# A change to a kernel

A Trainium2 kernel in raw Bass. Each change is traced through the code before it is run; then its result is given, and at the end why.

## The inputs

From the reference program:

~~~python
D_MODEL = 2048
BATCH = 1
SEQ = 512
DEPTH = 2
DEC_BATCH = 8
DEC_SEQ = 1
PAST_LEN = 512
PAGE_SIZE = 128
N_A = DEPTH // 2
N_B = DEPTH - N_A
D_POOL = D_MODEL
POOL_WINDOWS = (2, 4, 8, 16)
N_POOL_GROUPS = len(POOL_WINDOWS)
POOL_GROUP = D_POOL // N_POOL_GROUPS
POOL_BUF = max(POOL_WINDOWS) - 1
HEAD_DIM = 128
N_HEADS = D_MODEL // HEAD_DIM
N_KV = 4
GROUP_REP = N_HEADS // N_KV
D_ATT = N_HEADS * HEAD_DIM
D_KV = N_KV * HEAD_DIM
N_BRANCH = 3
CMP_LEN = 32
CMP_STRIDE = 16
SLC_BLOCK = 64
N_SEL = 8
WINDOW = 512
N_BUCKETS = 32
MAX_DISTANCE = 128
Q_BLOCK = 32
RMS_EPS = 1e-6
SCALE = HEAD_DIM ** -0.5
NEG_INF = -1e30
FORCE_SCORE = 1e9
kernel_name = 'yoco_pool_nsa_decode_step'
~~~

The reference program's inputs, by name, type and shape:

~~~text
x_prompt: float32 [1, 512, 2048]
x_sample: float32 [8, 1, 2048]
state_pool: float32 [1, 8, 15, 2048]
cache_k_cmp: float32 [40, 128, 4, 128]
cache_v_cmp: float32 [40, 128, 4, 128]
cache_k_slc: float32 [40, 128, 4, 128]
cache_v_slc: float32 [40, 128, 4, 128]
state_k_win: float32 [8, 512, 4, 128]
state_v_win: float32 [8, 512, 4, 128]
page_table: int32 [8, 4]
c_prompt: float32 [1, 2048]
c_sample: float32 [8, 2048]
g_norm: float32 [2, 2048]
w_ada: float32 [2, 2048, 6144]
b_ada: float32 [2, 6144]
w_in_a: float32 [1, 2048, 4096]
w_grp: float32 [1, 4, 512, 512]
pool_scale: float32 [1, 2048]
w_out_a: float32 [1, 2048, 2048]
g_kv: float32 [2048]
w_kv: float32 [2048, 3072]
pe_k: float32 [32, 128]
w_ck1: float32 [4096, 128]
w_ck2: float32 [128, 128]
pe_v: float32 [32, 128]
w_cv1: float32 [4096, 128]
w_cv2: float32 [128, 128]
rel_bias: float32 [32, 16]
w_in_b: float32 [1, 2048, 8240]
w_out_b: float32 [1, 2048, 2048]
g_final: float32 [2048]
~~~

## The kernel

This version passes the check below. Parts that the changes do not touch are left out, as marked.

~~~python
from contextlib import ExitStack
import numpy as np
import concourse.bass as bass
from concourse import mybir
F32 = mybir.dt.float32
F32R = mybir.dt.float32r
I32 = mybir.dt.int32
ALU = mybir.AluOpType
ACT = mybir.ActivationFunctionType
AX = mybir.AxisListType
P = 128
DM = 2048
KT = DM // P
TP, TS = 512, 8
T = TP + TS
HT = T // 2
NT = TP // P
ML = 48
NC = 9
NH, NKV, REP, HD = 16, 4, 4, 128
NBR = 3
PB = 15
WINDOWS = (2, 4, 8, 16)
NCMP = 31
CL, CS_ = 32, 16
NPG = 4
# ... lines 27 to 68 left out
def wait(eng, sem, value):
    if not (isinstance(value, int) and value <= 0):
        eng.wait_ge(sem, value)
class Own:
    def __init__(self, eng, sem):
        self.eng, self.sem, self.base, self.n = eng, sem, 0, 0
# ... lines 75 to 78 left out
    def turn(self, i, body):
        if isinstance(i, int) and i == 0:
            self.start = self.base + self.n
            self.base, self.n = self.start, 0
            body(i)
            self.per = self.n
            self.base, self.n = self.start + self.per, 0
        else:
            self.base, self.n = self.start + i * self.per, 0
            body(i)
            assert self.n == self.per
    def ended(self, turns):
        self.base, self.n = self.start + turns * self.per, 0
def looped(eng, own, turns, body, head=1, tail=0):
    for i in range(head):
        own.turn(i, body)
    if turns > head + tail:
        with eng.Fori(head, turns - tail) as i:
            own.turn(i, body)
    for i in range(turns - tail, turns):
        own.turn(i, body)
    own.ended(turns)
Q_U, Q_Z, Q_MIX, Q_OA, Q_KV, Q_G, Q_H, Q_OB = 0, 8, 16, 18, 26, 38, 39, 71
D_U, D_Z, D_MIX, D_OA, D_KV, D_G, D_H, D_OB = 0, 8, 16, 24, 32, 44, 45, 77
Q_END = 79
N_SEC, SEC = 6, 32
# ... lines 105 to 122 left out
def build(nc, ins, outs):
    A = ins
    (y_prompt, y_sample, pool_p, k_cmp_p, v_cmp_p, k_slc_p, v_slc_p, k_win_p, v_win_p,
     pool_s, k_cmp_s, v_cmp_s, k_slc_s, v_slc_s, k_win_s, v_win_s) = outs
    with ExitStack() as ctx:
        def sem(name):
            return ctx.enter_context(nc.semaphore(name))
# ... lines 130 to 147 left out
        PTAB = place("page_tab", [1, 32], I32)
# ... lines 149 to 152 left out
        Y = place("y", [P, KT, T])
        x_at = cursor[0]
        X = place("x", [P, KT, T])
# ... lines 156 to 181 left out
        CSILE = [None, place("c_hidden_early1", [P, NKV * NCMP])]
# ... lines 183 to 186 left out
        PGE = [place(f"pages_early{i}", [P, NPG, 512]) for i in range(2)]
        cursor[0] = BASE + 4 * 4096
        RTE = [place(f"rows_T_early{i}", [P, NKV, TP]) for i in range(2)]
        assert cursor[0] == BASE + 8 * 4096
        cursor[0] = y_at
        W1E = [place(f"w_c1_early{i}", [P, CL, P]) for i in range(2)]
        CSILE[0] = place("c_hidden_early0", [P, NKV * NCMP])
# ... lines 194 to 202 left out
        RMS = nc.alloc_sbuf_tensor_at("rms", [P, T], F32, offset=cursor[0] - T * 4)
        c_norm_end = cursor[0]
        RSTD = nc.alloc_sbuf_tensor_at("rstd", [P, T], F32, offset=(END - 2112) // 32 * 32)
# ... lines 206 to 210 left out
        PHI = [place("pooled_hi0", [P, 4, T], F32R)]
# ... lines 212 to 235 left out
        VCS = nc.alloc_sbuf_tensor_at("vc_sample", [NKV * NCMP, TS, P], F32, offset=c_at)
# ... lines 237 to 245 left out
        RT_T = [place(f"rows_T{i}", [P, NKV, TP]) for i in range(2)]
# ... lines 247 to 252 left out
        BH = place("bias_heads", [P, 2, 512])
# ... lines 254 to 257 left out
        QS = place("q_heads", [P, 2, TP])
        BC = place("bias_cmp", [NCMP, 2, TP])
        VCG = place("vc_group", [NCMP, P])
        GT = place("gate_rows", [P, NT, 48])
        assert cursor[0] <= c_norm_end, (cursor[0], c_norm_end)
        cursor[0] = keep_end
# ... lines 264 to 270 stand in the diff
        QPAD = [place(f"q_one_sample{i}", [P, NKV, 32]) for i in range(2)]
        KN = [place(f"k_new{i}", [P, NKV]) for i in range(2)]
        KCB = [place(f"kc_one_sample{i}", [P, NKV * NCMP]) for i in range(2)]
# ... lines 274 to 278 left out
        SD = [place(f"scores_sample{i}", [P, 513]) for i in range(2)]
        SC = place("scores_cmp", [P, NCMP])
# ... lines 281 to 288 left out
        OM = place("o_sample_tmp", [P, NH, TS])
# ... lines 290 to 301 left out
        def bank(name):
            return ctx.enter_context(nc.psum_tensor(name, [P, 512], F32))
        D = [bank(f"acc{i}") for i in range(4)]
        S = [bank(f"work{i}") for i in range(3)]
        O = bank("out_acc")
        g_scr = dram("g_scr", (NH, 2 * GLEN))
        b_scr = dram("b_scr", (NH, P, 512))
        c_scr = dram("c_scr", (NH, NCMP, TP))
        x_scr = dram("x_scr", (P, KT * T))
        vc_scr = dram("vc_scr", (NCMP, NKV * P))
        kcs_scr = dram("kcs_scr", (TS, P, NKV * NCMP))
        vcs_scr = dram("vcs_scr", (TS, NKV * NCMP, P))
        gd_scr = dram("gd_scr", (NBR, P))
# ... lines 315 to 320 left out
        a_used = sem("ada_used")
# ... lines 322 to 324 left out
        w_used = sem("w_used")
        first_done = sem("first_tile_done")
        acc_free = sem("acc_free")
# ... lines 328 to 355 left out
        s_uo = sem("u_rows_out")
        s_ps = sem("prefix_sums")
        s_pooled = sem("pooled_ready")
        s_pooled_s = sem("pooled_samples_ready")
        s_x0 = sem("x_first_out")
        s_x1 = sem("x_first_back")
        s_ph = sem("pooled_hi_ready")
        s_pl = sem("pooled_split")
        kv_copied = sem("kv_tiles_copied")
        kv_tr = sem("kv_turned")
        tm_ready = sem("token_rows_ready")
# ... lines 367 to 369 left out
        s_cw1 = [sem(f"compress_weights_in{i}") for i in range(2)]
        s_cwp = [sem(f"compress_weights_prompt_in{i}") for i in range(2)]
        s_co = [[sem(f"compressed_out{kv}{i}") for i in range(2)] for kv in range(2)]
        s_cin = [sem(f"compressed_in{kv}") for kv in range(2)]
        s_pt = sem("page_table_in")
# ... lines 375 to 379 left out
        cw1 = sem("hidden_done")
# ... lines 381 to 383 left out
        s_vcp = sem("vc_prompt_out")
# ... lines 385 to 388 left out
        s_gd = sem("gates_sample_out")
        hd_in = sem("head_data_in")
# ... lines 391 to 428 left out
        def flat(ap):
            return ap.rearrange("p a n -> p (a n)")
# ... lines 431 to 438 left out
        def _(sp):
            o = Own(sp, own["pe"])
            def load(q, j, src, n=256):
                wait(sp, lo_ready, 4 * q + j - 3)
                sp.dma_start(RAW[j][:, :, 0:n], src).then_inc(raw_full[j], 16)
# ... lines 444 to 449 left out
            def ada_load(n):
                s, half, k, b, _ = ada_tile_at(n)
                wait(sp, a_used, n + 1 - (RING0 if n < N_FIRST else RING))
                src = A["w_ada"][s // 3][P * k:P * k + P, DM * (s % 3):DM * (s % 3) + DM]
                src = src.rearrange("p (g h n) -> p g h n", g=4, h=2)[:, :, half, :]
                sp.dma_start(ADA[b][:, :, :], src).then_inc(a_full[b], 16)
            def page_loads(pg, i, b, free, value, cache):
                page = [sp.value_load(PTAB[0:1, bass.ds(b * NPG + t, 1)], min_val=0, max_val=cache.shape[0] - 1) for t in range(NPG)]
                wait(sp, free, value)
                for t in range(NPG):
# ... lines 460 to 470 stand in the diff
                ada_load(n)
            page_set(2)
            sp.wait_ge(s_t, 2)
# ... lines 474 to 482 left out
            sp.wait_ge(ctr, 64)
# ... lines 484 to 514 left out
            def state_load(i, b, state):
                src = state.rearrange("b (t p) g d -> b p t (g d)", p=P)
                src = src[bass.ds(b, 1)] if not isinstance(b, int) else src[b:b + 1]
# ... lines 518 to 529 left out
            for br in range(2):
                def vals(i, br=br):
                    for s in range(4):
                        b = 4 * i + s
                        m = 8 * br + b
                        if isinstance(m, int) and m < 4:
                            sp.wait_ge(ctr, 64 + 4 * (13 + m))
                        if br == 0:
                            page_loads(PG, s, b, pv, m - 3, A["cache_v_slc"])
                        else:
                            sp.wait_ge(pv, m - 3)
# ... lines 541 to 543 left out
            for t in range(5):
                for n in (10 + t, 15 + t):
                    sp.wait_ge(yn_ready[n % 2], n // 2 + 1)
                rows = P if t < NT else TS
                dst = y_prompt[0, t * P:(t + 1) * P] if t < NT else y_sample[:, 0]
                sp.dma_start(dst, YN[t][0:rows, :]).then_inc(yn_out, 16)
            sp.wait_ge(yn_out, 80)
        @block.gpsimd
# ... lines 552 to 558 stand in the diff
                                     A["g_final"].rearrange("(o n) -> o n", o=1), A["pool_scale"])):
                pool.dma_start(VEC[KT * v:KT * v + KT, :], src.rearrange("o (k p) -> (o k) p", p=P)).then_inc(s_rows, 16)
            pool.dma_start(BROW[:, :], A["b_ada"].rearrange("l (k p) -> (l k) p", p=P)).then_inc(s_rows, 16)
            for i, n in enumerate("kv"):
                pool.dma_start(W2[i][:, :], A[f"w_c{n}2"]).then_inc(s_cw, 16)
                pool.dma_start(PE_[i][:, :], A[f"pe_{n}"]).then_inc(s_cw, 16)
            pool.dma_start(RELA[0:32, :], A["rel_bias"]).then_inc(s_rel, 16)
            pool.dma_start(ONEH[:, :], A["onehots"]).then_inc(s_rel, 16)
            nc.gpsimd.memset(CTF[:, :, :], 0.0).then_inc(s_cz, 1)
            nc.gpsimd.memset(PEZ[:, :, :, :], 0.0).then_inc(s_cz, 1)
            def x_rows(t):
                if t >= 2:
                    pool.wait_ge(s_t, 2 + 4 * (t - 1))
                src = A["x_prompt"][0][t * P:(t + 1) * P] if t < NT else A["x_sample"].rearrange("b s d -> (b s) d")
                pool.dma_start(XN[t % 2][0:src.shape[0], :], src).then_inc(s_x[t % 2], 16)
            def apply(a):
                l = a
                for k in range(KT):
                    pool.wait_ge(tn_ready, KT * a + k + 1)
                    wait(pool, h_ready, 2 * KT * a + k - 2)
# ... lines 579 to 581 left out
            def compressed_out(n):
                b, kv = divmod(n, 2)
                pool.wait_ge(cout, n + 1)
                if kv == 0:
                    pool.dma_start(kcs_scr[b], KCT[b % 2][:, :]).then_inc(s_co[0][b % 2], 16)
                else:
                    pool.dma_start(vcs_scr[b], VCT[b % 2][:, :]).then_inc(s_co[1][b % 2], 16)
# ... lines 589 to 595 stand in the diff
                    pool.wait_ge(s_te, 2 + 20 + 6)
                    pool.dma_start(g_scr, GROW[:, :]).then_inc(s_gscr, 16)
                compressed_out(n)
            pool.wait_ge(s_gscr, 16)
# ... lines 600 to 606 stand in the diff
            pool.wait_ge(s_ute, 4)
            pool.dma_start(pool_p[0, 0], UT[0:PB, :]).then_inc(s_uo, 16)
            pool.dma_start(pool_s[0][:, PB - 1, :], UT[PB:PB + TS, :]).then_inc(s_uo, 16)
            for i in range(2):
                o(nc.gpsimd.memset(PAD[i][:, 0:16], 0.0))
            for g, w in enumerate(WINDOWS):
                for k in range(4 * g, 4 * g + 4):
# ... lines 614 to 616 left out
                    src, step = 0, 2
                    while step < w:
                        o(nc.gpsimd.tensor_tensor(PAD[1 - src][:, 16:16 + TP], PAD[src][:, 16:16 + TP], PAD[src][:, 16 - step:16 + TP - step], ALU.add))
                        src, step = 1 - src, 2 * step
                    s_ = PAD[src]
                    o(nc.gpsimd.tensor_tensor(s_[:, 16:32], s_[:, 16:32], CON[:, C_CNT + 16 * g:C_CNT + 16 * g + 16], ALU.mult))
                    o(nc.gpsimd.tensor_scalar(s_[:, 32:16 + TP], s_[:, 32:16 + TP], 1.0 / w, None, ALU.mult))
                    last = nc.gpsimd.tensor_tensor(u, s_[:, 16:16 + TP], u, ALU.subtract)
                    if k < 4 * g + 3:
                        o(last)
                last.then_inc(s_pooled, 1)
                pool.wait_ge(s_pooled, g + 1)
            pool.wait_ge(s_x0, 16)
# ... lines 630 to 637 stand in the diff
                                   allow_slow_non_contiguous=True).then_inc(s_bds, 16)
            pool.dma_start(c_scr, bass.AP(tensor=g_scr.tensor, offset=GLEN + 481, ap=[[2 * GLEN, NH], [-16, NCMP], [1, TP]])).then_inc(s_bscr, 16)
            pool.dma_start(pool_s[0][:, 0:PB - 1, :], A["state_pool"][0][:, 1:PB, :]).then_inc(s_copy, 16)
            for n in range(NH // 4):
                pool.wait_ge(w_used, 4 * Q_OA + 8 + 4 * n)
                pool.dma_start(b_scr[4 * n:4 * n + 4], bass.AP(tensor=g_scr.tensor, offset=4 * n * 2 * GLEN + P,
                                                               ap=[[2 * GLEN, 4], [-1, P], [1, 512]])).then_inc(s_bscr, 16)
            def kv_rows(i):
                for t in range(5):
                    n = 5 * i + t
# ... lines 648 to 653 stand in the diff
                    pool.dma_start(dst, TM[n % 4][0:rows, :]).then_inc(tm_out[n % 4], 16)
            pool.wait_ge(h_ready, 2 * KT)
            pool.dma_start(x_scr, flat(X[:, :, :])).then_inc(s_xs, 16)
# ... lines 657 to 661 left out
            pool.dma_start(vc_scr, VCP[:, :, :].rearrange("p g d -> p (g d)")).then_inc(s_vcp, 16)
            for kv in range(2):
                for i in range(2):
# ... lines 665 to 683 stand in the diff
                gd = lambda w: w.rearrange("(t p) (g d) -> g p t d", p=P, d=P)
                for br, v in enumerate((kv_out_p[3], kv_out_p[5])):
# ... lines 686 to 697 stand in the diff
                    if u < 2:
                        last = nc.gpsimd.tensor_tensor(
# ... lines 700 to 710 left out
            pool.wait_ge(w_used, 4 * Q_OB)
            nc.gpsimd.memset(PX[:, :], 0.0)
            nc.gpsimd.memset(ZERO[:, :], 0.0).then_inc(s_dm, 1)
            pool.dma_start(GD[:, :], bass.AP(tensor=gd_scr.tensor, offset=0, ap=[[1, P], [P, NBR]]),
                           allow_slow_non_contiguous=True).then_inc(s_bd, 16)
# ... lines 716 to 747 left out
        def _(act):
            o = Own(act, own["act"])
            def hi(q, j):
                act.wait_ge(raw_full[j], 16 * (q + 1))
                wait(act, w_used, 4 * q + j - 1)
                n = P if isinstance(q, int) and q == Q_G else 256
                nc.scalar.activation(HI[j % 2][:, :, 0:n], RAW[j][:, :, 0:n], ACT.Copy).then_inc(hi_ready, 1)
# ... lines 755 to 767 left out
            def rms(r):
                act.wait_ge(stat_done, r + 1)
                bank, to = (S, RMS) if r else (D, RSTD)
# ... lines 771 to 774 left out
            def hidden(n, kv, out, bank=2):
                act.wait_ge(cw1, n + 1)
                wait(act, cw2, n - 1)
                nc.scalar.activation(out[kv][:, :], (S[2] if bank == 2 else D[3])[:, 0:NKV * NCMP], ACT.Silu, bias=PEC[:, kv:kv + 1]).then_inc(csr, 1)
            def pages_out(n, slot, used=None):
                if used is None:
                    wait(act, cw1, n - 1)
                else:
                    act.wait_ge(dsc, used)
                for g in (1, 3):
                    act.wait_ge(ctr, 4 * n + g + 1)
                    if used is None:
                        nc.scalar.activation(RTE[slot][:, g, :].rearrange("p (l n) -> p l n", l=CS_),
                                             S[1][:, :].rearrange("p (n l) -> p l n", l=CS_), ACT.Copy).then_inc(ctre[1], 1)
                    else:
                        nc.scalar.activation(RT_T[slot][:, g, :], S[1][:, :], ACT.Copy).then_inc(ctre[1], 1)
            pages_out(0, 0)
            act.wait_ge(s_rows, 16 * 8)
            nc.scalar.activation(CSIL[:, :], CROW[:, :], ACT.Silu).then_inc(s_csil, 1)
            for n in range(15):
# ... lines 795 to 801 stand in the diff
                    squares(0, i)
                if n == 8:
# ... lines 804 to 808 left out
            def apply(a):
                l = (0, 1, None)[a]
                for k in range(KT + 1):
                    if k < KT:
                        act.wait_ge(tn_ready, KT * a + k + 1)
                        if a == 2:
                            nc.scalar.activation(X[:, k, :], TN[k % 2][:, :], ACT.Copy, scale=vec(3, k)).then_inc(hf_ready, 1)
# ... lines 816 to 818 left out
                        wait(act, h_ready, 2 * KT * a + k - 2)
                        nc.scalar.activation(HF[k % 3][:, 0:TP], TN[k % 2][:, 0:TP], ACT.Identity,
                                             scale=AMOD[:, l, k, 0:1], bias=MODT[:, ML * l + k, 0:1]).then_inc(hf_ready, 1)
                    if k and a < 2:
# ... lines 823 to 833 stand in the diff
                        hidden(17, 1, CSILP, 3)
            def y_rows(k4):
                for n in range(5 * k4, 5 * k4 + 5):
                    if n % 2 == 1:
# ... lines 838 to 840 left out
                        nc.scalar.activation(YN[t][0:rows, 512 * k4:512 * k4 + 512], S[1][0:rows, :], ACT.Copy).then_inc(yn_ready[1], 1)
            act.wait_ge(amod, 1)
            apply(0)
            def dense_tile(q, d, mm):
                if mm == 0:
                    act.wait_ge(first_done, d + 1)
                else:
                    act.wait_ge(w_used, 4 * q + 4)
            def evac(dst, mm):
                for half, h in enumerate(halves(dst)):
                    last = nc.scalar.activation(h, D[2 * mm + half][:, 0:HT], ACT.Copy)
                last.then_inc(acc_free, 1)
            def u_pairs(i):
                for q, j in ahead(Q_U + i):
                    if not (i == 0 and j in (1, 2)):
                        hi(q, j)
                for mm in range(2):
                    dense_tile(Q_U + i, D_U + i, mm)
                    evac(dyn(Y, 2 * i + mm).rearrange("p o t -> p (o t)"), mm)
            for i in range(8):
                u_pairs(i)
# ... lines 862 to 869 stand in the diff
                    for half, h in enumerate(halves(dyn(ZS, 2 * i + mm).rearrange("p o t -> p (o t)"))):
                        last = nc.scalar.activation(h, D[2 * mm + half][:, 0:HT], ACT.Silu)
                    last.then_inc(acc_free, 1)
            for i in range(8):
# ... lines 874 to 888 stand in the diff
                    pooled_hi(n // 2 + 1)
                hi(Q_MIX + (n + 1) // 4, (n + 1) % 4)
                if n:
                    for k in (2 * n - 2, 2 * n - 1):
                        act.wait_ge(acc_free, 2 * D_MIX + k + 1)
                        y_hi(0, k)
            for k in (14, 15):
                act.wait_ge(acc_free, 2 * D_MIX + k + 1)
# ... lines 897 to 972 left out
            def heads(i):
                for s in range(17):
                    if s < 16:
                        hi(Q_H + 4 * i + (s + 1) // 4, (s + 1) % 4)
                    if s >= 3 and s % 4 in (3, 0):
                        mm, blk = (0, s // 4) if s % 4 == 3 else (1, s // 4 - 1)
                        dense_tile(Q_H + 4 * i + blk, D_H + 4 * i + blk, mm)
                        if blk == 0:
# ... lines 981 to 984 left out
                            nc.scalar.activation(to, D[2 * mm + 1][:, TP - HT:HT], ACT.Copy, scale=SCALE).then_inc(acc_free, 1)
                        else:
                            wait(act, o_used, 6 * i)
# ... lines 988 to 990 left out
                            nc.scalar.activation(to, D[2 * mm + 1][:, TP - HT:HT], ACT.Silu).then_inc(acc_free, 1)
# ... lines 992 to 996 left out
            looped(act, o, 8, heads)
            pages_out(16, 0, 1)
            for br in range(2):
                def stage(i, br=br):
# ... lines 1001 to 1008 stand in the diff
                        if br == 0:
                            nc.scalar.activation(KCB[s][:, :], dyn(KCS, b).rearrange("p o n -> p (o n)"), ACT.Copy)
# ... lines 1011 to 1016 stand in the diff
                src = (SC[:, :], SD[0][:, :], SD[1][:, :])[n]
                nc.scalar.activation(src, src, ACT.Exp, bias=SST[:, n:n + 1], accum_out=SST[:, 4 + n:5 + n]).then_inc(sd_exp, 1)
# ... lines 1019 to 1026 left out
        def _(dve):
            o = Own(dve, own["dve"])
            V = nc.vector
            def lo(q, j):
                dve.wait_ge(hi_ready, 4 * q + j + 1)
                n = P if isinstance(q, int) and q == Q_G else 256
                V.tensor_tensor(LO[j % 2][:, :, 0:n], RAW[j][:, :, 0:n], HI[j % 2][:, :, 0:n].bitcast(F32), ALU.subtract).then_inc(lo_ready, 1)
# ... lines 1034 to 1070 left out
            def compress_out(n):
                b, kv = divmod(n, 2)
                dve.wait_ge(cw2, n + 1)
                if n < 16:
                    wait(dve, s_co[kv][b % 2], 16 * (b // 2))
                    if kv == 0:
                        V.tensor_copy(KCT[b % 2][:, :], O[:, 0:NKV * NCMP]).then_inc(cout, 1)
                    else:
                        V.tensor_copy(VCT[b % 2][:, :], O[0:NKV * NCMP, 0:P]).then_inc(cout, 1)
                elif kv == 0:
                    V.tensor_copy(KCP[:, :], O[:, 0:NKV * NCMP]).then_inc(cout, 1)
                else:
                    V.tensor_copy(flat(VCP[:, :, :]), O[0:NCMP, :]).then_inc(cout, 1)
            def pages_out(n, slot, used=None):
                if used is None:
                    wait(dve, cw1, n - 1)
                else:
                    dve.wait_ge(dsc, used)
                for g in (0, 2):
                    dve.wait_ge(ctr, 4 * n + g + 1)
                    if used is None:
                        V.tensor_copy(RTE[slot][:, g, :].rearrange("p (l n) -> p l n", l=CS_),
                                      S[0][:, :].rearrange("p (n l) -> p l n", l=CS_)).then_inc(ctre[0], 1)
                    else:
                        V.tensor_copy(RT_T[slot][:, g, :], S[0][:, :]).then_inc(ctre[0], 1)
# ... lines 1096 to 1101 left out
            for n in range(15):
                pages_out(n + 1, (n + 1) % 2)
                if n == 0:
                    dve.wait_ge(s_pe, 1)
                    V.tensor_copy(PEZ[:, :, :, 0:1].rearrange("p v l o -> p v (l o)"),
                                  O[:, 384:384 + 2 * CL].rearrange("p (v l) -> p v l", v=2)).then_inc(s_pee, 1)
                    dve.wait_ge(s_pe, 2)
# ... lines 1109 to 1115 stand in the diff
                for b in bias_of_set(n):
                    bias_rows(b)
# ... lines 1118 to 1132 left out
            def apply(a):
                for k in range(KT + 2):
                    if k < KT:
                        if a or k >= 2:
                            dve.wait_ge(hf_ready, KT * a + k - 1)
                            if a < 2:
                                wait(dve, hfs_ready, KT * a + k - 1)
                        V.tensor_tensor(TN[k % 2][:, :], X[:, k, :], RSTD[:, :], ALU.mult).then_inc(tn_ready, 1)
                    if a == 2 and k in (7, 11, 15, 17):
                        y_rows({7: 0, 11: 1, 15: 2, 17: 3}[k])
# ... lines 1143 to 1153 stand in the diff
                        for j in range(4):
                            last = V.memset(RAW[j][:, :, 48:P], 0.0)
                        last.then_inc(s_gz, 1)
                    if a == 1 and k == KT + 1:
                        compress_out(16)
# ... lines 1159 to 1187 left out
            last.then_inc(s_pooled_s, 1)
            los_mods(Q_Z, {0: 3, 4: 4})
            def pooled_lo(g):
                dve.wait_ge(s_ph, g + 1)
                V.tensor_tensor(PLO[g % 2][:, :, :], Y[:, 4 * g:4 * g + 4, :], PHI[g % 2][:, :, :].bitcast(F32), ALU.subtract).then_inc(s_pl, 1)
# ... lines 1193 to 1198 stand in the diff
                if n in (2, 4):
                    pooled_lo(n // 2 + 1)
                lo(Q_MIX + (n + 1) // 4, (n + 1) % 4)
                if n == 1:
                    mod_out(5)
                for mm in range(2):
                    if mm == 0:
                        dve.wait_ge(first_done, D_MIX + n + 1)
                    else:
                        dve.wait_ge(w_used, 4 * Q_MIX + n + 1)
# ... lines 1209 to 1212 left out
                    last.then_inc(acc_free, 1)
# ... lines 1214 to 1218 left out
            def resid(l, q0, d0):
                def body(i, last=None):
                    for q, j in ahead(q0 + i):
                        if not (l == 1 and isinstance(i, int) and i == 7 and j == 0):
                            lo(q, j)
                        if j == 2 and not (isinstance(i, int) and i == 0):
# ... lines 1225 to 1232 stand in the diff
                            dve.wait_ge(first_done, d0 + i + 1)
                        else:
                            dve.wait_ge(w_used, 4 * (q0 + i) + 4)
                        x = dyn(X, m).rearrange("p o t -> p (o t)")
# ... lines 1237 to 1239 left out
                        V.scalar_tensor_tensor(out=x[:, HT:TP], in0=b[:, 0:TP - HT], scalar=gate[:, 0:1], in1=x[:, HT:TP], op0=ALU.mult, op1=ALU.add)
                        dve.wait_ge(acc_free, 2 * (d0 + i) + mm - 1)
                        o(V.tensor_tensor(RT[mm][:, :], b[:, TP - HT:HT], gate[:, 1:NC], ALU.mult))
                        V.tensor_tensor(x[:, TP:T], x[:, TP:T], RT[mm][:, :], ALU.add).then_inc(acc_free, 1)
# ... lines 1244 to 1250 stand in the diff
                                       op0=ALU.mult, op1=ALU.subtract).then_inc(h_ready, 1)
            def beside(j):
# ... lines 1253 to 1300 left out
            W_AT = [0, 1, 3, 6]
# ... lines 1302 to 1427 left out
            for br in range(NBR):
                dst = yd if br == 0 else OM[:, :, :]
# ... lines 1430 to 1443 left out
        def _(pe):
            o = Own(pe, own["pe"])
            mm_, tr = nc.tensor.matmul, nc.tensor.transpose
# ... lines 1447 to 1479 left out
            def bias_rows(n):
# ... lines 1481 to 1485 left out
                mm_(D[n % 2][0:NH, 0:w], RELA[:, :], ONEH[:, at:at + w], start=True, stop=True).then_inc(s_t, 1)
            def stat(r):
                pe.wait_ge(sq_used, KT * (r + 1))
# ... lines 1489 to 1501 stand in the diff
                        first = (l % CS_) * (TP // CS_) + l // CS_
                        at = src[:, :, first:first + NCMP]
# ... lines 1504 to 1509 stand in the diff
                wait(pe, cout, n)
                if kv == 0:
                    last = mm_(O[:, 0:NKV * NCMP], W2[0][:, :], hid[0][:, :], start=True, stop=True)
                elif not prompt:
                    last = mm_(O[0:NKV * NCMP, 0:P], hid[1][:, :], W2[1][:, :], start=True, stop=True)
# ... lines 1515 to 1518 left out
            def position_terms():
                pe.wait_ge(s_cw, 16 * 4)
                for kv in range(2):
                    last = tr(O[:, 384 + CL * kv:384 + CL * kv + CL], PE_[kv][:, :], ident[0:CL, 0:CL])
# ... lines 1523 to 1529 stand in the diff
                                   start=(l < 4), stop=(l >= CL - 4), skip_group_check=True)
                last.then_inc(s_pe, 1)
                pe.wait_ge(s_pee, 2)
                for kv in range(2):
                    last = mm_(O[:, 2 * P + kv:2 * P + kv + 1], PER[:, P * kv:P * kv + P], ones[:, 0:1], start=True, stop=True)
                last.then_inc(s_pe, 1)
            pe.wait_ge(s_pg[0], 64)
            turn_pages(0, PGE[0])
# ... lines 1538 to 1548 stand in the diff
                    turn_pages(1, PGE[1])
                    position_terms()
                if n:
                    second(n - 1, (n - 1) % 2, CSILE)
# ... lines 1553 to 1570 left out
            def products(out, slot, kk, mm, hi_src, lo_src, k, first, end, n=P):
                cols_ = slice(mm * P, mm * P + n)
                for part, src in ((HI, hi_src), (HI, lo_src), (LO, hi_src)):
                    for half in range(2):
# ... lines 1575 to 1581 stand in the diff
                for mm in range(2):
                    if j == 0:
                        wait(pe, acc_free, 2 * d + mm - 1)
                    for kk in range(4):
# ... lines 1586 to 1591 stand in the diff
                    for j in range(4):
                        quad(q0 + i, d0 + i, j, ready if isinstance(i, int) and i == 0 else None)
                looped(pe, o, n, body)
            def pairs_mods(q0, d0, n0, ready, turned):
# ... lines 1596 to 1606 left out
            pe.wait_ge(acc_free, 16)
# ... lines 1608 to 1701 left out
            W_AT = [0, 1, 3, 6]
            def turn(i, u):
                n = 6 * i + u
                pe.wait_ge(p_ready, n + 1)
                if u < 2:
                    for t in range(NT):
                        last = tr(S[0][0:NCMP, P * t:P * t + P], PR[:, NCMP * t:NCMP * t + NCMP], ident)
                else:
                    for b, at, j in ((0, 0, 0), (1, 0, 1), (1, 3, 3), (2, 0, 2)):
                        for t in range(j, NT):
                            c = (at + t - j) * P
                            src = (W_AT[t] + j) * P
                            last = tr(S[b][:, c:c + P], PR[:, src:src + P], ident)
                last.then_inc(b_done, 1)
            def values(i, u):
# ... lines 1717 to 1720 left out
                wait(pe, o_used, n)
                if br == 0:
                    last = mm_(O[:, :], VCG[:, :], PT[0:NCMP, 0:512], start=True, stop=True)
                else:
                    for j, at in ((0, 0), (1, 512), (2, 1024), (3, 512 + 384)):
                        last = mm_(O[:, P * j:512], VG[:, br - 1, j, :], PT[:, at:at + 512 - P * j], start=(j == 0), stop=(j == 3),
                                   skip_group_check=True)
# ... lines 1728 to 1740 stand in the diff
                            scores(i, u)
                values(i, 5)
            looped(pe, o, 8, heads)
            pe.wait_ge(s_dm, 1)
            pe.wait_ge(acc_free, 2 * D_OB)
# ... lines 1746 to 1754 left out
            for br in range(2):
                def keys(i, br=br):
                    for s in range(4):
# ... lines 1758 to 1761 left out
                        pe.wait_ge(qp_ready, m + 1)
                        for c in ctre:
# ... lines 1764 to 1775 stand in the diff
                last = mm_(D[b][:, :], ZERO[:, :], Y[:, 0, 0:512], start=False, stop=True, skip_group_check=True)
            last.then_inc(sd_pe, 1)
# ... lines 1778 to 1780 left out
            mm_(S[1][:, 0:9], PTC[:, :], CON[0:NKV * NCMP, C_OVL:C_OVL + 9], start=True, stop=True).then_inc(sd_pe, 1)
# ... lines 1782 to 1784 left out
            mm_(S[2][:, 0:9], CON[:, C_RSUM:C_RSUM + P], IMP[:, :], start=True, stop=True).then_inc(sd_pe, 1)
# ... lines 1786 to 1790 left out
            pe.wait_ge(s_cin[1], 16)
# ... lines 1792 to 1835 left out
def kernel(**inputs):
# ... lines 1837 to 1842 left out
    ins = {n: nc.dram_tensor(f"in_{n}", a.shape, mybir.dt.from_np(a.dtype), kind="ExternalInput").ap() for n, a in arrays.items()}
# ... lines 1844 to 1847 left out
~~~

## The check

Each version is built for the chip and then run in the instruction-level simulator with its race detector on. The run must end, and the outputs must be finite and agree with the reference within bounds. A version can fail by a data race, a semaphore race, a deadlock, NaN or inf, wrong values, a read of memory that it has not written, or a refusal by the build. The simulator fills memory that was never written with NaN and refuses most reads of bytes that still belong to an earlier tile. The race detector takes semaphore waits and drains, with what follows from them, as order. Queue order serves between TensorE's matmuls and transposes, except in the row-tile case below; on another engine it does not order a compute instruction's write after an earlier compute instruction's read, whatever the distance. It also counts as data races, when nothing orders them, two engines on one PSUM bank and 32-partition quadrant, reads included; two matmuls from different row tiles of one tiling mode into one bank and quadrant; and two Pool instructions in which different Q7 cores both read or both write the same 16 partitions, the cores being counted from each operand's start partition. A wait on an engine's compute instruction covers its earlier compute instructions. Most reads of SBUF or PSUM bytes last written under another tensor's name are refused, padding included.

## Change 1, to the kernel above

~~~diff
--- before.py
+++ after.py
@@ -264,7 +264,7 @@
         SZD = place("z_silu_sample", [P, NBR, NH, TS])
         QD = place("q_sample", [P, NH, TS])
         STAT = place("row_stats", [P, 16])
-        GF = nc.alloc_sbuf_tensor_at("gates_T", [48, T], F32, offset=y_at)
+        GF = nc.alloc_sbuf_tensor_at("gates_T", [48, T], F32, offset=y_at + 3 * T * 4)
         assert cursor[0] <= END, cursor[0]
         cursor[0] = h_at
         cursor[0] = h_at
@@ -460,11 +460,15 @@
                     sp.dma_start(pg[i][:, t, :], cache[bass.ds(page[t], 1)].rearrange("o t g d -> (o t) (g d)")).then_inc(s_pg[i], 16)
             def page_set(n):
                 page_loads(PGE, n % 2, n // 2, ctr, 4 * n - 4, A["cache_" + "kv"[n % 2] + "_cmp"])
-            def w_c1(dst, kv, done):
-                sp.dma_start(dst[kv][:, :, :], A["w_c" + "kv"[kv] + "1"].rearrange("(l p) n -> p l n", p=P)).then_inc(done[kv], 16)
-            w_c1(W1E, 0, s_cw1)
+            def w_c1(dst, kv, done, part=0, parts=1):
+                n = CL // parts
+                src = A["w_c" + "kv"[kv] + "1"].rearrange("(l p) n -> p l n", p=P)
+                sp.dma_start(dst[kv][:, part * n:part * n + n, :], src[:, part * n:part * n + n, :]).then_inc(done[kv], 16)
+            sp.dma_start(PTAB[:, :], A["page_table"].rearrange("b n -> (b n)").rearrange("(o n) -> o n", o=1)).then_inc(s_pt, 16)
+            w_c1(W1E, 0, s_cw1, 0, 2)
             sp.wait_ge(s_pt, 16)
             page_set(0)
+            w_c1(W1E, 0, s_cw1, 1, 2)
             w_c1(W1E, 1, s_cw1)
             page_set(1)
             for n in range(5):
@@ -552,7 +556,6 @@
         def _(pool):
             o = Own(pool, own["pool"])
             pool.dma_start(CON[:, :], A["consts"]).then_inc(s_con, 16)
-            pool.dma_start(PTAB[:, :], A["page_table"].rearrange("b n -> (b n)").rearrange("(o n) -> o n", o=1)).then_inc(s_pt, 16)
             pool.dma_start(CROW[0:1, :], A["c_prompt"]).then_inc(s_rows, 16)
             pool.dma_start(CROW[1:NC, :], A["c_sample"]).then_inc(s_rows, 16)
             for v, src in enumerate((A["g_norm"][0:1], A["g_norm"][1:2], A["g_kv"].rearrange("(o n) -> o n", o=1),
@@ -589,7 +592,7 @@
             pool.wait_ge(ctr, 4)
             x_rows(0)
             x_rows(1)
-            for n in range(14):
+            for n in range(13):
                 if n in (0, 2, 4):
                     x_rows(2 + n // 2)
                 if n == 11:
@@ -600,7 +603,7 @@
             pool.wait_ge(amod, 1)
             apply(0)
             pool.dma_start(x_scr, flat(X[:, :, :])).then_inc(s_x0, 16)
-            for n in range(14, 16):
+            for n in range(13, 16):
                 compressed_out(n)
             pool.wait_ge(s_x0, 16)
             pool.dma_start(SPN[:, :], A["state_pool"][0].rearrange("b t d -> (b t) d")).then_inc(s_sp, 16)
@@ -630,8 +633,8 @@
             for c in range(4):
                 pool.wait_ge(acc_free, 2 * (D_MIX + 2 * c + 2))
                 pool.dma_start(flat(X[:, 4 * c:4 * c + 4, :]), x_scr[:, 4 * c * T:4 * (c + 1) * T]).then_inc(s_x1, 16)
-            for g in range(NKV):
-                for b in range(TS):
+            def sample_bias(b):
+                for g in range(NKV):
                     r = 32 * g + 4 * b
                     pool.dma_start(bd_scr[r:r + 4, :], g_scr[4 * g:4 * g + 4, 0:513]).then_inc(s_bds, 16)
                     pool.dma_start(bcd_scr[r:r + 4, :], g_scr[4 * g:4 * g + 4, 31:31 + 16 * NCMP:16],
@@ -648,6 +651,8 @@
                     if n < 2 * TS:
                         c, b = divmod(n, TS)
                         pool.dma_start((k_win_s, v_win_s)[c][b, 0:TP - 1], A[("state_k_win", "state_v_win")[c]][b, 1:TP]).then_inc(s_copy, 16)
+                    elif n < 3 * TS:
+                        sample_bias(n - 2 * TS)
                     pool.wait_ge(tm_ready, n + 1)
                     rows = P if t < NT else TS
                     dst = kv_out_p[i][t * P:(t + 1) * P] if t < NT else kv_out_s[i]
@@ -665,19 +670,19 @@
                     pool.wait_ge(s_co[kv][i], 16 * 4)
             pool.dma_start(KCS[:, :, :], kcs_scr.rearrange("b p n -> p b n")).then_inc(s_cin[0], 16)
             pool.wait_ge(h_ready, 3 * KT)
-            pool.dma_start(VCS[:, :, :], vcs_scr.rearrange("b p n -> p b n")).then_inc(s_cin[1], 16)
-            pool.wait_ge(acc_free, 2 * (D_G + 1))
-            for br in range(NBR):
-                for g in range(NKV):
-                    pool.dma_start(bass.AP(tensor=gd_scr.tensor, offset=br * P + g * 32, ap=[[1, REP], [4, TS]]),
-                                   GF[br * NH + g * REP:br * NH + g * REP + REP, TP:T],
-                                   allow_slow_non_contiguous=True).then_inc(s_gd, 16)
-            pool.wait_ge(s_gd, 16 * 12)
             pool.wait_ge(s_xs, 16)
-            pool.wait_ge(s_vcp, 16)
             pool.wait_ge(s_bscr, 16 * (1 + NH // 4))
             for s in range(4):
                 pool.wait_ge(tm_out[s], 16 * len([n for n in range(30) if n % 4 == s]))
+            def gates_out():
+                pool.wait_ge(acc_free, 2 * (D_G + 1))
+                for br in range(NBR):
+                    for g in range(NKV):
+                        pool.dma_start(bass.AP(tensor=gd_scr.tensor, offset=br * P + g * 32, ap=[[1, REP], [4, TS]]),
+                                       GF[br * NH + g * REP:br * NH + g * REP + REP, TP:T],
+                                       allow_slow_non_contiguous=True).then_inc(s_gd, 16)
+                pool.dma_start(VCS[:, :, :], vcs_scr.rearrange("b p n -> p b n")).then_inc(s_cin[1], 16)
+                pool.wait_ge(s_gd, 16 * 12)
             def head_loads(i):
                 wait(pool, c_done, 6 * i)
                 g = i // 2
@@ -686,12 +691,16 @@
                     src = gd(v)
                     src = src[bass.ds(g, 1)] if not isinstance(g, int) else src[g:g + 1]
                     pool.dma_start(VG[:, br, :, :], src.rearrange("o p t d -> (o p) t d")).then_inc(hd_in, 16)
+                h2 = lambda w: (w[bass.ds(i * 2, 2)] if not isinstance(i, int) else w[2 * i:2 * i + 2]).rearrange("h p n -> p h n")
+                pool.dma_start(BH[:, :, :], h2(b_scr)).then_inc(hd_in, 16)
+                pool.dma_start(BC[:, :, :], h2(c_scr)).then_inc(hd_in, 16)
+                if isinstance(i, int) and i == 0:
+                    pool.wait_ge(s_vcp, 16)
                 vs = vc_scr.rearrange("n (g d) -> g n d", d=P)
                 vs = vs[bass.ds(g, 1)] if not isinstance(g, int) else vs[g:g + 1]
                 pool.dma_start(VCG[:, :], vs.rearrange("o n d -> (o n) d")).then_inc(hd_in, 16)
-                h2 = lambda w: (w[bass.ds(i * 2, 2)] if not isinstance(i, int) else w[2 * i:2 * i + 2]).rearrange("h p n -> p h n")
-                pool.dma_start(BH[:, :, :], h2(b_scr)).then_inc(hd_in, 16)
-                pool.dma_start(BC[:, :, :], h2(c_scr)).then_inc(hd_in, 16)
+                if isinstance(i, int) and i == 0:
+                    gates_out()
                 for u in range(6):
                     n = 6 * i + u
                     pool.wait_ge(r_ready, n + 1)
@@ -795,7 +804,8 @@
                 pages_out(n + 1, (n + 1) % 2)
                 if n == 0:
                     act.wait_ge(s_pee, 3)
-                hidden(n, n % 2, CSILE)
+                if n < 14:
+                    hidden(n, n % 2, CSILE)
                 for i in squares_of_set(n):
                     if i == 0:
                         act.wait_ge(s_te, 22)
@@ -823,11 +833,12 @@
                         act.wait_ge(hf_ready, KT * a + k)
                         act.wait_ge(hfs_ready, KT * a + k)
                         nc.scalar.activation(HH[:, k - 1, :], HF[(k - 1) % 3][:, :], ACT.Copy).then_inc(hhi_ready, 1)
-                    if a == 0 and k == 10:
+                    if a == 0 and k == 3:
+                        hidden(14, 0, CSILE)
+                    if a == 0 and k == 8:
                         hidden(15, 1, CSILE, 3)
-                        hi(Q_U, 0)
-                    if a == 0 and k in (12, 15):
-                        hi(Q_U, (k - 9) // 3)
+                    if a == 0 and k in (5, 10, 14):
+                        hi(Q_U, {5: 0, 10: 1, 14: 2}[k])
                     if a == 1 and k == 10:
                         hidden(16, 0, CSILP)
                     if a == 1 and k == KT:
@@ -862,8 +873,16 @@
                 if i % 4 == 3:
                     mod_rows(2 + i // 4)
             act.wait_ge(s_x0, 16)
+            def pooled_hi(g):
+                wait(act, w_used, 4 * Q_MIX + 2 * (g - 1))
+                nc.scalar.activation(PHI[g % 2][:, :, :], Y[:, 4 * g:4 * g + 4, :], ACT.Copy).then_inc(s_ph, 1)
             def z_pairs(i):
                 for q, j in ahead(Q_Z + i):
+                    if q == Q_MIX:
+                        act.wait_ge(s_uo, 32)
+                        act.wait_ge(s_pooled, 4)
+                        act.wait_ge(s_pooled_s, 1)
+                        pooled_hi(0)
                     hi(q, j)
                 for mm in range(2):
                     dense_tile(Q_Z + i, D_Z + i, mm)
@@ -874,15 +893,8 @@
                 z_pairs(i)
                 if i % 4 == 3:
                     mod_rows(4 + i // 4)
-            def pooled_hi(g):
-                wait(act, w_used, 4 * Q_MIX + 2 * (g - 1))
-                nc.scalar.activation(PHI[g % 2][:, :, :], Y[:, 4 * g:4 * g + 4, :], ACT.Copy).then_inc(s_ph, 1)
             def y_hi(n, k):
                 nc.scalar.activation(HH[:, k, :], Y[:, k, :], ACT.Copy).then_inc(ys_hi, 1)
-            act.wait_ge(s_uo, 32)
-            act.wait_ge(s_pooled, 4)
-            act.wait_ge(s_pooled_s, 1)
-            pooled_hi(0)
             pooled_hi(1)
             for n in range(8):
                 if n in (2, 4):
@@ -1001,8 +1013,6 @@
                     for s in range(2):
                         b = 2 * i + s
                         m = 8 * br + b
-                        if m < 15:
-                            pages_out(17 + m, 1 - s, m + 2)
                         act.wait_ge(dsc, m + 1)
                         if br == 0 and isinstance(b, int) and b == 0:
                             act.wait_ge(s_cin[0], 16)
@@ -1011,6 +1021,8 @@
                         kt_ = (KS if br == 0 else KW)
                         kn = kt_[:, :, bass.ds(b + TP, 1)] if not isinstance(b, int) else kt_[:, :, b + TP:b + TP + 1]
                         nc.scalar.activation(KN[s][:, :], kn.rearrange("p g o -> p (g o)"), ACT.Copy).then_inc(kst, 1)
+                        if m < 15:
+                            pages_out(17 + m, 1 - s, m + 2)
                 looped(act, o, 4, stage, 4)
             for n in range(3):
                 act.wait_ge(sd_step, n + 1)
@@ -1109,7 +1121,7 @@
                     V.tensor_copy(PER[:, :], O[:, 0:2 * P]).then_inc(s_pee, 1)
                     dve.wait_ge(s_pe, 3)
                     V.tensor_copy(PEC[:, :], O[:, 2 * P:2 * P + 2]).then_inc(s_pee, 1)
-                if n:
+                if n and n < 14:
                     compress_out(n - 1)
                 for g in rows_of_set(n):
                     x_turned(g)
@@ -1143,11 +1155,15 @@
                     if k >= 2 and a < 2:
                         dve.wait_ge(hhi_ready, 2 * KT * a + k - 1)
                         V.tensor_tensor(HL[:, k - 2, :], HF[(k - 2) % 3][:, :], HH[:, k - 2, :].bitcast(F32), ALU.subtract).then_inc(h_ready, 1)
+                    if a == 0 and k == 3:
+                        compress_out(13)
                     if a == 0 and k == 9:
+                        dve.wait_ge(cw1, 16)
+                    if a == 0 and k in (9, 11, 15):
+                        lo(Q_U, {9: 0, 11: 1, 15: 2}[k])
+                    if a == 0 and k == 10:
                         compress_out(14)
-                    if a == 0 and k in (11, 13, 16):
-                        lo(Q_U, {11: 0, 13: 1, 16: 2}[k])
-                    if a == 0 and k == 14:
+                    if a == 0 and k == KT + 1:
                         compress_out(15)
                     if a == 1 and k == 12:
                         dve.wait_ge(cw1, 17)
@@ -1193,6 +1209,7 @@
             def y_lo(n, k):
                 dve.wait_ge(ys_hi, KT * n + k + 1)
                 V.tensor_tensor(HL[:, k, :], Y[:, k, :], HH[:, k, :].bitcast(F32), ALU.subtract).then_inc(ys, 1)
+            dve.wait_ge(a_used, N_SEC * SEC - 3)
             pooled_lo(0)
             pooled_lo(1)
             for n in range(8):
@@ -1225,8 +1242,8 @@
                             square_sum(l + 1, i - 1)
                         if last is not None:
                             last(j)
-                    if l == 0 and isinstance(i, int) and i == 0:
-                        dve.wait_ge(s_x1, 64)
+                    if l == 0 and i % 2 == 0:
+                        dve.wait_ge(s_x1, 16 * (i // 2 + 1))
                     for mm in range(2):
                         m = 2 * i + mm
                         if mm == 0:
@@ -1244,7 +1261,7 @@
                 return body
             dve.wait_ge(mt_ready, 6)
             turn_a = resid(0, Q_OA, D_OA)
-            looped(dve, o, 7, turn_a, 2)
+            looped(dve, o, 7, turn_a, 7)
             def kv_lo(k):
                 dve.wait_ge(hhi_ready, KT + k + 1)
                 V.scalar_tensor_tensor(out=HL[:, k, :], in0=X[:, k, :], scalar=vec(2, k), in1=HH[:, k, :].bitcast(F32),
@@ -1489,13 +1506,13 @@
                 for half in range(2):
                     last = mm_(((S if r else D)[half])[:, 0:HT], ones, (SUM if r else SUM0)[:, half * HT:(half + 1) * HT], start=True, stop=True)
                 last.then_inc(stat_done, 1)
-            def turn_pages(n, pg):
-                for g in range(NKV):
+            def turn_pages(n, pg, groups=range(NKV)):
+                for g in groups:
                     wait(pe, ctre[g % 2], 2 * n + g // 2)
                     for t in range(NPG):
                         last = tr(S[g % 2][:, P * t:P * t + P], pg[:, t, P * g:P * g + P], ident)
                     last.then_inc(ctr, 1)
-            def hidden(n, kv, src, w1, by_residue=True, bank=2):
+            def hidden(n, kv, src, w1, by_residue=True, bank=2, between=None):
                 wait(pe, csr, n if bank == 2 else n - 1)
                 for l in range(CL):
                     if by_residue:
@@ -1504,6 +1521,8 @@
                     else:
                         at = src[:, :, l:l + CS_ * (NCMP - 1) + 1:CS_]
                     last = mm_((S[2] if bank == 2 else D[3])[:, 0:NKV * NCMP], w1[kv][:, l, :], at, start=(l == 0), stop=(l == CL - 1))
+                    if l == 11 and between is not None:
+                        between()
                 last.then_inc(cw1, 1)
             def second(n, kv, hid, prompt=False):
                 pe.wait_ge(csr, n + 1)
@@ -1523,7 +1542,7 @@
                 last.then_inc(s_pe, 1)
                 pe.wait_ge(s_pee, 1)
                 for kv in range(2):
-                    pe.wait_ge(s_cw1[kv], 16)
+                    pe.wait_ge(s_cw1[kv], 16 if kv else 32)
                     for l in range(CL):
                         c = l % 4
                         last = mm_(O[32 * c:32 * c + 32, P * kv:P * kv + P], PEZ[:, kv, l, :], W1E[kv][:, l, :],
@@ -1538,11 +1557,12 @@
             for n in range(16):
                 if n and n < 15:
                     pe.wait_ge(s_pg[(n + 1) % 2], 64 * ((n + 1) // 2 + 1))
-                    turn_pages(n + 1, PGE[(n + 1) % 2])
+                    turn_pages(n + 1, PGE[(n + 1) % 2], (0, 1))
                 for c in ctre:
                     pe.wait_ge(c, 2 * n + 2)
-                pe.wait_ge(s_cw1[n % 2], 16)
-                hidden(n, n % 2, RTE[n % 2], W1E, True, 2 if n < 15 else 3)
+                pe.wait_ge(s_cw1[n % 2], 16 if n % 2 else 32)
+                hidden(n, n % 2, RTE[n % 2], W1E, True, 2 if n < 15 else 3,
+                       (lambda: turn_pages(n + 1, PGE[(n + 1) % 2], (2, 3))) if n and n < 15 else None)
                 if n == 0:
                     conditions()
                     pe.wait_ge(s_pg[1], 64)
@@ -1575,7 +1595,7 @@
                         last = mm_(out[half][0:n, 0:HT], part[slot][:, kk, cols_], src[:, k, half * HT:(half + 1) * HT],
                                    start=(first and part is HI and src is hi_src), stop=(end and part is LO))
                 return last
-            def quad(q, d, j, ready=None):
+            def quad(q, d, j, ready=None, between=None):
                 pe.wait_ge(lo_ready, 4 * q + j + 1)
                 if ready is not None:
                     pe.wait_ge(ready[0], ready[1] + 4 * (j + 1))
@@ -1586,6 +1606,8 @@
                         last = products(D[2 * mm:2 * mm + 2], j % 2, kk, mm, HH, HL, 4 * j + kk, j == 0 and kk == 0, j == 3 and kk == 3)
                     if mm == 0 and j == 3:
                         last.then_inc(first_done, 1)
+                    if mm == 0 and between is not None:
+                        between()
                 last.then_inc(w_used, 1)
             def pairs(q0, d0, n, ready):
                 def body(i):
@@ -1728,13 +1750,11 @@
                 last.then_inc(c_done, 1)
             def heads(i):
                 for s in range(16):
-                    quad(Q_H + 4 * i + s // 4, D_H + 4 * i + s // 4, s % 4)
+                    u = (s - 5) // 2
+                    quad(Q_H + 4 * i + s // 4, D_H + 4 * i + s // 4, s % 4, None,
+                         (lambda: turn(i, u)) if s >= 5 and s % 2 == 1 else None)
                     if s >= 6 and s % 2 == 0:
                         values(i, (s - 6) // 2)
-                    if s >= 4 and s % 2 == 0:
-                        u = (s - 4) // 2
-                        if u < 6:
-                            turn(i, u)
                     if s >= 3 and s % 2 == 1:
                         u = (s - 3) // 2
                         if u < 6:
@@ -1764,12 +1784,14 @@
                             pe.wait_ge(c, 32 + 2 * m + 2)
                         pe.wait_ge(kst, m + 1)
                         for g in range(NKV):
-                            r = slice(32 * g, 32 * g + 32)
-                            q = QPAD[s % 2][:, g, :]
-                            mm_(D[br][r, :], q, RT_T[s % 2][:, g, :], start=False, stop=False, skip_group_check=True)
-                            last = mm_(D[2][r, br:br + 1], q, KN[s % 2][:, g:g + 1], start=False, stop=False, skip_group_check=True)
-                            if br == 0:
-                                last = mm_(D[3][r, 0:NCMP], q, KCB[s % 2][:, NCMP * g:NCMP * g + NCMP], start=False, stop=False, skip_group_check=True)
+                            mm_(D[br][32 * g:32 * g + 32, :], QPAD[s % 2][:, g, :], RT_T[s % 2][:, g, :], start=False, stop=False, skip_group_check=True)
+                        for g in range(NKV):
+                            last = mm_(D[2][32 * g:32 * g + 32, br:br + 1], QPAD[s % 2][:, g, :], KN[s % 2][:, g:g + 1],
+                                       start=False, stop=False, skip_group_check=True)
+                        if br == 0:
+                            for g in range(NKV):
+                                last = mm_(D[3][32 * g:32 * g + 32, 0:NCMP], QPAD[s % 2][:, g, :], KCB[s % 2][:, NCMP * g:NCMP * g + NCMP],
+                                           start=False, stop=False, skip_group_check=True)
                         last.then_inc(dsc, 1)
                 looped(pe, o, 2, keys, 2)
             for b in range(4):
~~~

### Trace

1. Hunks in order.
 - `GF` moves three rows up inside the Y region.
 - SP loads `PTAB` itself, and `w_c1` for k is split in two on `s_cw1[0]`.
 - Pool drops its `PTAB` load, and `compressed_out(13)` moves behind `apply(0)`.
 - The `bd_scr`/`bcd_scr` copies become `sample_bias(b)`, called at n = 16..23 of `kv_rows`.
 - The `gd_scr` and `VCS` transfers move into `head_loads(0)`, and the `s_vcp` wait moves before `VCG`.
 - ACT: `hidden(14)`, `hidden(15)` and `hi(Q_U, ..)` get new places in `apply(0)`, `pooled_hi(0)` enters `z_pairs`, and the KN/KCB copies precede `pages_out`.
 - DVE: `compress_out(13..15)` and `lo(Q_U, ..)` move, an `a_used` wait is added, the `s_x1` wait becomes stepped, and the first residual loop is fully unrolled.
 - PE: page turns 2 and 3 go inside `hidden`, `turn` goes inside `quad`, and the key matmuls are regrouped.

2. `s_cw1[0]`: two transfers add 32. Both PE waits become 32 for kv 0 and stay 16 for kv 1. Halves are 16 of the 32 l rows, disjoint and complete. `PTAB` is one transfer on `s_pt`, waited for by SP before `value_load`. These counts close.

3. Page turns. For n = 1, `turn_pages(2, PGE[0], (0, 1))` runs first, then groups 2 and 3 after l = 11. Group 2 waits `ctre[0]` >= 2*2+1 = 5, that is group 0 of set 2 evacuated. DVE and ACT evacuate once `cw1` >= 1, which `hidden(0)` gave. The turns use S[0], S[1]; the open group is in S[2]. At n = 14 set 15 goes to slot 1, last read by `hidden(13)`, and `cw1` >= 14 covers it. The lambda runs in its own iteration, so n is right.

4. Could the delayed `hidden(14)` lock? PE `second(14)` needs `csr` 15 (ACT, k = 3) and `cout` 14 (DVE, k = 3). PE `hidden(15)` needs `csr` 14, given by `hidden(13)` in ACT's loop. `second(15)` needs `csr` 16 (ACT k = 8) and `cout` 15 (DVE k = 10). The place of `stat(0)` on PE is left out; nothing printed makes a cycle. Pool's `compressed_out(13)` after `apply(0)` frees nothing that DVE needs: `compress_out(15)` waits `s_co[1][1]` >= 48, from n = 3, 7, 11.

5. Does `hi(Q_U, 0)` at k = 5 overwrite live bytes? It now follows only `hidden(14)`, hence `cw1` >= 15, while `lo` gets `dve.wait_ge(cw1, 16)`. `RTE` fills BASE + 4*4096 to BASE + 8*4096, 8192 bytes each. If HI and LO are the two pairs there, HI meets slot 0, read last by `hidden(14)`, and LO meets slot 1, read last by `hidden(15)`. The placement of HI and LO is left out, so no failure is claimed. `hi(Q_U, 2)` needs `w_used` 1, from a first quad that needs only k <= 10 work on both engines.

6. `pooled_hi(0)`: its three waits `s_uo`, `s_pooled`, `s_pooled_s` travel with it. It no longer follows `mod_rows(5)`; the DVE side gains `a_used` >= 6*32-3 = 189 before the PLO write. The bytes under PHI[0] cannot be formed from the print. `s_ph` order stays 0, 1, 2, 3.

7. The stepped wait. Pool issues, for c = 0..3, `pool.wait_ge(acc_free, 2 * (D_MIX + 2 * c + 2))` and then a transfer to `X[:, 4c:4c+4]` with `.then_inc(s_x1, 16)`. Thresholds are 2*18 = 36, 40, 44, 48. No line in that loop waits on `s_x1`. DVE formerly waited once for 64, the total. Now i = 0 waits 16, i = 2 waits 32, i = 4 waits 48, i = 6 waits 64. Is transfer 0 finished before transfer 1 is issued? The only link between them is `acc_free`, raised by the evacuation of mix tiles, which says nothing about a transfer.

8. When DVE reaches i = 0, it has evacuated all sixteen mix tiles, so `acc_free` may be 48 and all four transfers may be in flight. The value 16 can then be made of increments of transfers 0 and 1 together, or of 1 alone. The Trainium skill's page "DMA: Bandwidth & Descriptors" states that two transfers in flight on one semaphore let a wait pass before the first has landed, and that completion through one queue is not ordered. Could another wait close it? `mt_ready`, `first_done` and `w_used` come from compute engines; none printed is tied to `x_scr` data. So X rows 0 and 1 are read by `scalar_tensor_tensor` behind an ambiguous wait. The same holds at i = 2 and i = 4; i = 6 is sound. Unrolling makes `i % 2` legal, but does not order the increments.

9. Other multi-transfer semaphores for comparison: `s_rows` is waited at 8*16 with 8 transfers, `s_uo` at 32 with two, `tm_out` and `s_co` are per slot. `s_gd` is waited at 192 with 12 transfers. Only `s_x1` has partial waits with later transfers free to fly.

10. `GF` and `head_loads(0)`: the `GF` read is waited for by `s_gd` 192 before Pool issues the loads of head turn 1. `GF` occupies Y row 3. If turn i writes rows 2i and 2i+1, row 3 belongs to turn 1, behind those loads; the writer is left out. The reordered `hd_in` transfers keep their total; the waits on them are left out.

11. Heads: `turn(0)` runs mid-quad 5, before `scores(i, 1)`, and `values(i, 0)` follows quad 6 before `turn(1)` mid-quad 7. That is the old relative order; `turn(5)` is at s = 15, before the last `values`. The `b_done` waiters are left out. In the sample stage the KN/KCB copies keep their `dsc` >= m+1 wait, and `kst` now comes earlier, so PE waits less. The regrouped key matmuls write the same bytes.

12. Ranking: the `s_x1` partial waits are ambiguous by structure on every schedule that analysis of order considers, and they come before the head and sample phases. The unseen placements in steps 5 and 6 are weaker. The forecast is a semaphore race at `dve.wait_ge(s_x1, 16 * (i // 2 + 1))`, with i = 0. A pass would require the four Pool transfers to be taken as completing in order.

Verdict before the run: it fails with a semaphore race (chance of passing: 22 in 100).

### Result

The version failed with a semaphore race.

~~~text
SemaphoreRace: DVE (I-6210) waits for semaphore $160 x_first_back >= 16, which can be met by Pool (I-3334) (incremented it to 16) and also by Pool (I-3340) (incremented it to 64): on hardware the wait may pass after either.
~~~

## Trying a fix

Steps 7 and 8 found this fault: DVE I-6210 waits for x_first_back ($160) >= 16, while Pool I-3334 and I-3340 may both be in flight. Pool must issue each transfer behind the previous one's completion; restoring DVE's single wait for 64 would discard the stepped wait.

~~~diff
--- before.py
+++ after.py
@@ -633,4 +633,5 @@
             for c in range(4):
                 pool.wait_ge(acc_free, 2 * (D_MIX + 2 * c + 2))
+                wait(pool, s_x1, 16 * c)
                 pool.dma_start(flat(X[:, 4 * c:4 * c + 4, :]), x_scr[:, 4 * c * T:4 * (c + 1) * T]).then_inc(s_x1, 16)
             def sample_bias(b):
~~~

With the Pool waits at 16, 32 and 48, every increment outside a DVE count is ordered after those inside it, so the stepped waits are unambiguous. The transfers depend on nothing that DVE does behind its s_x1 waits, so no cycle arises. The remaining risk is a second fault hidden by this one: the moved GF and VCS transfers, the regrouped heads or the sample stage, whose placements and some waits are left out. A pass is somewhat likelier than not. Chance of passing: 72 in 100.

The patched version passed the check.

The run confirms that Pool's waits for 16, 32 and 48 make the stepped waits unambiguous for the checker; the patched version was not run on a chip. The fault is cured, with more order than needed: the four loads no longer overlap, and Pool's queue is held. "Pool must issue each transfer behind the previous one's completion" is false: a semaphore per load at `.then_inc(s_x1, 16)`, with DVE's waits to match, would also serve.

## Why change 1 failed

The rule is that of the Trainium skill's "DMA: Bandwidth & Descriptors", as in step 8. The kernel before the change was protected by a single wait for 64, the sum of all four loads, before the first use of X. On a chip the failing wait could pass before X rows 0 to 3 have landed, and DVE would update stale rows; that page settles the harm, and no chip run shows it.

The trace in hindsight. The trace's forecast was right, by the right cause. Steps 7 and 8 decided it: thresholds 36, 40, 44, 48 and DVE waits 16, 32, 48, 64 recount correctly, and 64 at i = 6 is the only full sum. Step 9's "Only `s_x1` has partial waits" rests partly on left-out lines, such as the waits on `hd_in`. Steps 4, 5, 6, 10 and 11 also left points open on unprinted lines: `stat(0)`'s place, the HI, LO and PHI placements, the writer of Y row 3, the `b_done` waiters. The patched version keeps all of that code, so its pass settles them for the checker, not for a chip. The message names only the wait for 16; the same fault at 32 and 48 is likely, not run.

To carry over. When one wait for the total of several DMAs is split into stepped waits, check whether later DMAs on that semaphore can already be in flight; if so, give each awaited DMA, or each group awaited together, its own semaphore, or order every increment that a wait does not count after that wait or after the increments that it counts. Issuing each DMA only after the one before has completed does the latter, and gives up their overlap.
